# A change to a kernel

A Trainium2 kernel in raw Bass. Each change is traced through the code before it is run; then its result is given, and at the end why.

## The inputs

From the reference program:

~~~python
D_MODEL = 1024
BATCH = 1
SEQ = 2048
DEPTH = 1
GRID_W = 64
CTX_LEN = 256
D_MIX = D_MODEL
D_CONF = D_MIX // 4
D_SC = D_MIX // 4
GLA_HEADS = 4
GLA_DK = D_MIX // 4 // GLA_HEADS
GLA_DV = D_MIX // 2 // GLA_HEADS
GLA_RANK = 16
GLA_TAU = 16.0
GLA_CHUNK = 32
CONF_K = 31
SC_K = 3
N_EXPERTS = 16
EC_FACTOR = 2
D_EXPERT = D_MODEL
EPS = 1e-6
CONF_IN = 2 * D_CONF
GLA_QK = GLA_HEADS * GLA_DK
GLA_V = GLA_HEADS * GLA_DV
SC_IN = 3 * D_SC
OFF_Q = CONF_IN
OFF_K = OFF_Q + GLA_QK
OFF_V = OFF_K + GLA_QK
OFF_AF = OFF_V + GLA_V
OFF_AB = OFF_AF + GLA_RANK
OFF_R = OFF_AB + GLA_RANK
OFF_SC = OFF_R + GLA_V
D_IN = OFF_SC + SC_IN
SPLITS = [OFF_Q, OFF_K, OFF_V, OFF_AF, OFF_AB, OFF_R, OFF_SC]
kernel_name = 'hybrid_conformer_gla_shortconv_ec_moe_dit'
_drawn_inputs = setup_inputs
def setup_inputs(seed: int = 0) -> dict:
    key = jax.random.key(seed)
    ks = jax.random.split(key, 32)
    f32 = jnp.float32
    nrm = lambda k, shape, scale: jax.random.normal(k, shape, f32) * scale
    L = DEPTH
    return {
        'x': nrm(ks[0], (BATCH, SEQ, D_MODEL), 1.0),
        'c': nrm(ks[1], (BATCH, D_MODEL), 1.0),
        'ctx': nrm(ks[2], (BATCH, CTX_LEN, D_MODEL), 1.0),
        'c_ctx': nrm(ks[3], (D_MODEL,), 1.0),
        'ada_w': nrm(ks[4], (L, D_MODEL, 6 * D_MODEL), 0.5 * D_MODEL ** -0.5),
        'ada_b': nrm(ks[5], (L, 6 * D_MODEL), 0.02),
        'norm1_w': 1.0 + nrm(ks[6], (L, D_MODEL), 0.02),
        'norm2_w': 1.0 + nrm(ks[7], (L, D_MODEL), 0.02),
        'w_in': nrm(ks[8], (L, D_MODEL, D_IN), D_MODEL ** -0.5),
        'conf_dw_w': nrm(ks[9], (L, CONF_K, D_CONF), CONF_K ** -0.5),
        'conf_dw_b': nrm(ks[10], (L, D_CONF), 0.02),
        'conf_ln_w': 1.0 + nrm(ks[11], (L, D_CONF), 0.02),
        'conf_ln_b': nrm(ks[12], (L, D_CONF), 0.02),
        'gla_wa_f': nrm(ks[13], (L, GLA_RANK, GLA_QK), GLA_RANK ** -0.5),
        'gla_ba_f': nrm(ks[14], (L, GLA_QK), 0.02),
        'gla_wa_b': nrm(ks[15], (L, GLA_RANK, GLA_QK), GLA_RANK ** -0.5),
        'gla_ba_b': nrm(ks[16], (L, GLA_QK), 0.02),
        'gla_gn_w': 1.0 + nrm(ks[17], (L, GLA_V), 0.02),
        'sc_w': nrm(ks[18], (L, SC_K, D_SC), SC_K ** -0.5),
        'sc_b': nrm(ks[19], (L, D_SC), 0.02),
        'w_out': nrm(ks[20], (L, D_MIX, D_MODEL), D_MIX ** -0.5),
        'router_w': nrm(ks[21], (L, D_MODEL, N_EXPERTS), D_MODEL ** -0.5),
        'exp_w1': nrm(ks[22], (L, N_EXPERTS, D_MODEL, D_EXPERT), D_MODEL ** -0.5),
        'exp_w3': nrm(ks[23], (L, N_EXPERTS, D_MODEL, D_EXPERT), D_MODEL ** -0.5),
        'exp_w2': nrm(ks[24], (L, N_EXPERTS, D_EXPERT, D_MODEL), D_EXPERT ** -0.5),
        'final_norm_w': 1.0 + nrm(ks[25], (D_MODEL,), 0.02),
    }
def setup_inputs(seed=0):
    import zlib
    import numpy as np
    out = dict(_drawn_inputs(seed))
    spreads = {}
    factors = {'ctx': 6.679,
     'c_ctx': 8.0,
     'norm1_w': 6.098,
     'norm2_w': 23.129,
     'conf_dw_b': 64.0,
     'conf_ln_w': 200.0,
     'conf_ln_b': 200.0,
     'gla_wa_f': 3.759,
     'gla_ba_f': 64.0,
     'gla_wa_b': 2.969,
     'gla_ba_b': 64.0,
     'gla_gn_w': 64.0,
     'sc_b': 64.0,
     'final_norm_w': 22.204}
    for name, (base, spread) in spreads.items():
        noise = np.random.default_rng([zlib.crc32(name.encode()), seed]).standard_normal(out[name].shape)
        drawn = base * np.exp(spread * noise) if base else spread * noise
        out[name] = __import__('jax').numpy.asarray(drawn.astype(out[name].dtype))
    for name, factor in factors.items():
        out[name] = (out[name] * factor).astype(out[name].dtype)
    return out
~~~

## The kernel

This version passes the check below. Parts that the changes do not touch are left out, as marked.

~~~python
import math
from contextlib import ExitStack
import concourse.bass as bass
from concourse import mybir
F32 = mybir.dt.float32
F32R = mybir.dt.float32r
BF16 = mybir.dt.bfloat16
I32 = mybir.dt.int32
U32 = mybir.dt.uint32
ALU = mybir.AluOpType
ACT = mybir.ActivationFunctionType
AX = mybir.AxisListType
P = 128
D = 1024
KD = D // P
L = 2048
LC = 256
LT = L + LC
NT = L // P
# ... lines 20 to 23 left out
DCONF = 256
HEADS = 4
DK = 64
DV = 128
# ... lines 28 to 33 left out
NE = 16
CAP = 256
# ... lines 36 to 45 left out
def alloc(nc, stack):
    def sb(name, shape, dt=F32):
        return stack.enter_context(nc.sbuf_tensor(name, shape, dt))
    def ps(name, shape, dt=F32):
        return stack.enter_context(nc.psum_tensor(name, shape, dt))
# ... lines 51 to 53 left out
    def link(ins):
        n[0] += 1
        ins.then_inc(sem, 1)
        eng.wait_ge(sem, n[0])
# ... lines 58 to 61 left out
    for _ in range(4):
# ... lines 63 to 66 left out
def phase_input(nc, v, sem):
    with ExitStack() as st:
        sb, ps = alloc(nc, st)
# ... lines 70 to 110 left out
        with nc.Block() as block:
            @block.sync
            def _(sp):
                for dst, src in loads:
                    sp.dma_start(dst, src).then_inc(s_vec, 16)
                for i in range(18):
                    if i >= 6:
                        g = next(n for n, m in enumerate(groups) if i - 6 in m)
                        sp.wait_ge(s_tp, 8 * (g + 1))
                    sp.dma_start(xb[i % 6][:, :], xsrc(i)).then_inc(s_x[i % 6], 16)
            @block.gpsimd
            def _(pool):
                pool.memset(v.ident[:, :], 0.0).then_inc(s_id, 1)
                pool.memset(v.ones[:, :], 1.0).then_inc(s_id, 1)
                pool.memset(v.epsc[:, :], EPS).then_inc(s_id, 1)
                pool.wait_ge(s_id, 3)
                pool.affine_select(out=v.ident[:, :], in_=v.ident[:, :], compare_op=ALU.not_equal, fill=1.0,
                                   base=0, pattern=[[-1, P]], channel_multiplier=1).then_inc(s_id, 1)
                def store(b):
                    if b < FIRST:
                        return
                    pool.wait_ge(s_mev, b + 1)
                    pool.dma_start(v.mods[:, b * 256:(b + 1) * 256], mrow[b % 8][:, :]).then_inc(s_mst, 16)
                for b in range(NBLK):
                    if b >= 3:
                        store(b - 3)
                    if b >= 3:
                        pool.wait_ge(s_mm, b - 2)
                    pool.dma_start(adaw[b % 3][:, :, :],
                                   v.ada_w[0, :, b * 256:(b + 1) * 256].rearrange("(k p) n -> p k n", p=P)
                                   ).then_inc(s_ada[b % 3], 16)
                for b in range(NBLK - 3, NBLK):
                    store(b)
                pool.wait_ge(s_mst, 16 * (NBLK - FIRST))
            @block.tensor
            def _(pe):
                pe.wait_ge(s_vec, 16 * len(loads))
                pe.wait_ge(s_id, 4)
                nc.tensor.transpose(tpb[0][:, 0:NVR], vrow[0:NVR, :], v.ident[0:NVR, 0:NVR]).then_inc(s_vt, 1)
# ... lines 150 to 181 left out
            def _(act):
                act.wait_ge(s_cols, 1)
                nc.scalar.activation(st1[:, :], v.vcol[:, R_C:R_C + 16], ACT.Exp, scale=-1.0).then_inc(s_sexp, 1)
                def squares(g):
                    for i in groups[g]:
# ... lines 187 to 189 left out
                        nc.scalar.activation(junk[:, :], xb[i % 6][:, :], ACT.Square,
                                             accum_out=ssq[:, i:i + 1]).then_inc(s_sq, 1)
# ... lines 192 to 202 left out
                for g in range(len(groups)):
# ... lines 204 to 208 left out
                    for k in range(KD):
# ... lines 210 to 212 left out
                        nc.scalar.activation(hf[n % 4][:, 0:2 * P], tpb[n % 4][:, 0:2 * P], ACT.Identity,
                                             bias=v.shift1[:, s, k:k + 1], scale=v.scale1[:, s, k:k + 1]
# ... lines 215 to 217 left out
            def _(dve):
# ... lines 219 to 248 left out
                nc.vector.scalar_tensor_tensor(v.scale1[:, :, :], modt[:, :, 8:16], 1.0,
                                               v.vcol[:, R_N1:R_N1 + 8].unsqueeze(1).to_broadcast([P, 2, 8]),
                                               ALU.add, ALU.mult).then_inc(s_mod, 1)
# ... lines 252 to 266 left out
def phase_project(nc, v, sem):
# ... lines 268 to 273 left out
    with ExitStack() as st:
        sb, ps = alloc(nc, st)
# ... lines 276 to 294 left out
        last, sent = [None] * 4, [0] * 4
# ... lines 296 to 306 left out
        with nc.Block() as block:
            @block.sync
            def _(sp):
                for i, (col, kind) in enumerate(tiles):
                    m = width(i)
                    if i >= 2:
                        sp.wait_ge(s_lo, i - 1)
                    sp.dma_start(wraw[i % 2][:, :, 0:m],
                                 v.w_in[0, :, col:col + m].rearrange("(k p) n -> p k n", p=P)
                                 ).then_inc(s_w[i % 2], 16)
            @block.gpsimd
            def _(pool):
                for i, (col, kind) in enumerate(tiles):
                    if kind in "ga":
                        continue
                    for n in range(blocks(i)):
                        _, tok, w = area(n)
                        pool.wait_ge(s_ev, before(i) + n + 1)
                        pool.dma_start(v.uT[col:col + width(i), tok:tok + w], stage[slot_of[i, n]][0:width(i), 0:w]
                                       ).then_inc(s_st[slot_of[i, n]], 16)
                for ch in range(2):
                    pool.wait_ge(s_cv, len(taps))
                    pool.dma_start(v.accT[ch * P:(ch + 1) * P, :], acc[:, ch, :]).then_inc(s_acc, 16)
                pool.wait_ge(s_acc, 32)
                for slot in range(4):
                    pool.wait_ge(s_st[slot], 16 * sent[slot])
# ... lines 333 to 361 left out
            def _(dve):
                done = 0
                for i, (col, kind) in enumerate(tiles):
# ... lines 365 to 375 left out
                    if i >= first_conv + 1:
                        share = -(-len(taps) // (n_tiles - first_conv - 2))
                        for t, ch in taps[done:done + share]:
# ... lines 379 to 382 left out
                            if s == 0:
                                nc.vector.tensor_scalar(acc[:, ch, :], zbuf[:, ch, :], wcol,
                                                        v.vcol[:, R_DWB + ch:R_DWB + ch + 1],
                                                        ALU.mult, ALU.add).then_inc(s_cv, 1)
                            else:
                                dve.wait_ge(s_cv, done - 1)
                                lo, hi = max(0, -s), min(GRID_W, GRID_W - s)
                                nc.vector.scalar_tensor_tensor(a3[:, :, lo:hi], z3[:, :, lo + s:hi + s], wcol,
                                                               a3[:, :, lo:hi], ALU.mult, ALU.add).then_inc(s_cv, 1)
# ... lines 392 to 422 left out
def phase_gla(nc, v, sem):
# ... lines 424 to 431 left out
    with ExitStack() as st:
        sb, ps = alloc(nc, st)
        qd, kd = sb("qd", [P, L]), sb("kd", [P, LT])
        vt = [sb(f"vt{i}", [P, LT]) for i in range(2)]
        k1, q1, kc, q4 = ([sb(f"{n}{i}", [P, L]) for i in range(2)] for n in ("k1", "q1", "kc", "q4"))
# ... lines 437 to 460 left out
        S = {n: sem("c_" + n) for n in (
            "wz", "c0", "c1", "const", "wab", "af0", "af1", "z", "ab", "mn", "l", "ln", "sub", "scn", "mg", "d1", "d2",
            "te", "t", "eg", "e1", "e2", "e3", "e4", "k3", "q1", "k1", "q4", "u", "ue", "fw", "bw", "s", "p",
            "o", "oe", "ost0", "ost1", "al", "k", "q", "v0", "v1")}
# ... lines 465 to 469 left out
        with nc.Block() as block:
            @block.gpsimd
            def _(pool):
# ... lines 473 to 482 left out
                pool.affine_select(out=dg[:, :], in_=dg[:, :], compare_op=ALU.not_equal, fill=2.0,
                                   base=0, pattern=[[-1, P]], channel_multiplier=1).then_inc(S["c1"], 1)
                pool.affine_select(out=m_up[:, :], in_=m_up[:, :], compare_op=ALU.is_ge, fill=0.0,
                                   base=0, pattern=[[-1, P]], channel_multiplier=1).then_inc(S["c1"], 1)
                pool.affine_select(out=m_low[:, :], in_=m_low[:, :], compare_op=ALU.is_gt, fill=0.0,
                                   base=0, pattern=[[1, P]], channel_multiplier=-1).then_inc(S["c1"], 1)
# ... lines 489 to 503 left out
            def _(sp):
                def loads(h):
                    wait(sp, "k1", h)
# ... lines 507 to 540 left out
            def _(pe):
# ... lines 542 to 612 left out
                for h in range(HEADS + 2):
# ... lines 614 to 622 left out
                    if y:
# ... lines 624 to 627 left out
                        pe.wait_ge(S["k1"], g + 1)
# ... lines 629 to 633 left out
            def _(act):
# ... lines 635 to 669 left out
                for h in range(HEADS + 2):
                    x, y, g, b = h < HEADS, 0 < h <= HEADS, h - 1, h % 2
                    for n, (o, w) in enumerate(PIECES):
                        if x:
                            act.wait_ge(S["z"], h * NPC + (n + 1))
                            wait(act, "d2", h)
                            nc.scalar.activation(tmp[:, o:o + w], zb[n % 2][:, 0:w], ACT.Abs,
                                                 bias=v.vcol[:, R_BA + h:R_BA + h + 1]).then_inc(S["ab"], 1)
                        if y:
                            turned(g, n)
                    if x:
                        act.wait_ge(S["ab"], NPC * (h + 1))
                        nc.scalar.activation(tmp[:, :], tmp[:, :], ACT.Exp, scale=-1.0).then_inc(S["l"], 1)
                        act.wait_ge(S["l"], h + 1)
                        nc.scalar.activation(tmp[:, :], tmp[:, :], ACT.Ln, bias=1.0).then_inc(S["ln"], 1)
# ... lines 685 to 695 left out
                    if x:
                        act.wait_ge(S["d2"], h + 1)
                        nc.scalar.activation(k3[b][:, :], k3[b][:, :], ACT.Exp, scale=-1.0 / TAU).then_inc(S["e3"], 1)
                        nc.scalar.activation(eg[b][:, :], mg[:, 1, :], ACT.Exp, scale=1.0 / TAU).then_inc(S["eg"], 1)
# ... lines 700 to 703 left out
                        nc.scalar.activation(k1[b][:, :], k1[b][:, :], ACT.Exp, scale=-1.0 / TAU).then_inc(S["e2"], 1)
# ... lines 705 to 707 left out
            def _(dve):
                def decays(h):
# ... lines 710 to 712 left out
                    for n, (o, w) in enumerate(PIECES):
                        dve.wait_ge(S["ab"], h * NPC + (n + 1))
                        nc.vector.tensor_scalar(a[:, o:o + w], zb[n % 2][:, 0:w], v.vcol[:, R_BA + h:R_BA + h + 1],
                                                0.0, ALU.add, ALU.min).then_inc(S["mn"], 1)
# ... lines 717 to 721 left out
                    nc.vector.tensor_tensor_scan(tmp[DK:P, ::-1], begin[DK:P, :], a[DK:P, ::-1], 0.0,
                                                 ALU.mult, ALU.add).then_inc(S["scn"], 1)
# ... lines 724 to 769 left out
                def finish(h):
# ... lines 771 to 776 left out
                    nc.vector.tensor_tensor(k1[b][:, :], k1[b][:, :], kd[:, LC:], ALU.mult).then_inc(S["k1"], 1)
# ... lines 778 to 792 left out
def phase_mix(nc, v, sem):
# ... lines 794 to 796 left out
    with ExitStack() as st:
        sb, ps = alloc(nc, st)
# ... lines 799 to 803 left out
        bank = [[ps(f"bm{j}{i}", [P, 512]) for i in range(NBK)] for j in range(2)]
        S = {n: sem("m_" + n) for n in ("z", "sc", "w0", "w1", "whi", "wlo", "mean", "xm", "sq", "used", "ms", "ln",
                                        "rs", "scale", "cat", "silu", "gated", "mid", "dl", "short")}
# ... lines 807 to 815 left out
        with nc.Block() as block:
            @block.sync
            def _(sp):
                def gates_in(h):
                    sp.wait_ge(S["cat"], NBK * (h - 1))
                    sp.dma_start(sr[h % 2][:, :], v.uT[OFF_R + h * DV:OFF_R + (h + 1) * DV, LC:]
                                 ).then_inc(s_r[h], 16)
                def w_in(*which):
                    for i in which:
                        k, half = pieces[i]
                        if i >= 2:
                            sp.wait_ge(S["wlo"], i - 1)
                        sp.dma_start(wr[i % 2][:, :], v.w_out[0, k * P:(k + 1) * P, half * HALF:(half + 1) * HALF]
                                     ).then_inc(S[f"w{i % 2}"], 16)
                for ch in range(2):
                    sp.dma_start(v.cat[:, ch, :], v.accT[ch * P:(ch + 1) * P, :]).then_inc(S["z"], 16)
                sp.dma_start(v.cat[:, 2, :], v.oT[0:DV, :]).then_inc(s_o[0], 16)
                w_in(*range(8))
                sp.wait_ge(S["short"], 1)
                for j in (1, 2, 0):
                    r = OFF_SC + j * DCONF + P
                    sp.dma_start(scu[:, j, :], v.uT[r:r + P, LC:]).then_inc(S["sc"], 16)
                w_in(8, 9)
                gates_in(2)
                w_in(*range(10, 14))
                gates_in(3)
                w_in(14, 15)
            @block.gpsimd
            def _(pool):
                def gated(ch):
                    pool.wait_ge(S["sc"], 48 * (ch + 1))
                    pool.tensor_tensor(scu[:, 2, :], scu[:, 2, :], scu[:, 1, :], ALU.mult).then_inc(S["gated"], 1)
                def out(ch):
                    pool.wait_ge(S["mid"], ch + 1)
                    y = v.cat[:, 6 + ch, :]
                    pool.tensor_tensor(y, y, scu[:, 0, :], ALU.mult).then_inc(S["short"], 1)
                for ch in range(2):
                    gated(ch)
                    out(ch)
                pool.wait_ge(S["short"], 2)
            @block.tensor
            def _(pe):
                pe.wait_ge(S["z"], 32)
                for n in range(NBK):
                    for ch in range(2):
                        last = nc.tensor.matmul(bank[1][n][:, :], v.ones[:, :], v.cat[:, ch, cols(n)],
                                                start=(ch == 0), stop=(ch == 1))
                    last.then_inc(S["mean"], 1)
                for i, (g, n, ch) in enumerate(squares):
                    pe.wait_ge(S["sq"], i + 1)
                    if g == 1:
                        pe.wait_ge(S["xm"], n + 1)
                    if g >= 2:
                        pe.wait_ge(S["ln"], (g - 2) * NBK + n + 1)
                    last = nc.tensor.matmul(bank[g % 2][n][:, :], v.ones[:, :], sq[i % 2][:, :],
                                            start=(g > 0 or ch == 0), stop=(g > 0 or ch == 1))
                    last.then_inc(S["used"], 1)
            @block.scalar
            def _(act):
# ... lines 875 to 889 left out
                def root(g):
                    for n in range(NBK):
                        act.wait_ge(S["used"], of_group[g][(n + 1) * len(of_group[g]) // NBK - 1] + 1)
                        if g:
                            act.wait_ge(S["scale"], NBK * (g - 1) + n + 1)
                        nc.scalar.activation(rs[n][:, :], bank[g % 2][n][:, :], ACT.Ln, bias=v.epsc[:, :],
                                             scale=1.0 / (DV if g else DCONF)).then_inc(S["ln"], 1)
                    for n in range(NBK):
                        act.wait_ge(S["ln"], NBK * g + n + 1)
                        nc.scalar.activation(rs[n][:, :], rs[n][:, :], ACT.Exp, scale=-0.5).then_inc(S["rs"], 1)
                for j in (1, 2, 0):
                    r = OFF_SC + j * DCONF
                    act.dma_start(scu[:, j, :], v.uT[r:r + P, LC:]).then_inc(S["sc"], 16)
# ... lines 903 to 916 left out
                for ch in range(2):
                    nc.scalar.activation(v.cat[:, ch, :], v.cat[:, ch, :], ACT.Silu,
                                         bias=v.vcol[:, R_LNB + ch:R_LNB + ch + 1],
                                         scale=v.vcol[:, R_LNW + ch:R_LNW + ch + 1]).then_inc(S["silu"], 1)
                act.wait_ge(S["silu"], 2)
            @block.vector
            def _(dve):
                link = linker(dve, S["dl"])
# ... lines 925 to 930 left out
                def short(ch):
# ... lines 932 to 935 left out
                    link(nc.vector.tensor_scalar(y, xh, w(1), v.vcol[:, R_SCB + ch:R_SCB + ch + 1], ALU.mult, ALU.add))
                    link(nc.vector.scalar_tensor_tensor(y[:, 1:], xh[:, :L - 1], w(0), y[:, 1:], ALU.mult, ALU.add))
                    nc.vector.scalar_tensor_tensor(y[:, :L - 1], xh[:, 1:], w(2), y[:, :L - 1],
                                                   ALU.mult, ALU.add).then_inc(S["mid"], 1)
                for n in range(NBK):
                    dve.wait_ge(S["mean"], n + 1)
                    z = v.cat[:, 0:2, cols(n)]
                    mean = bank[1][n][:, :].unsqueeze(1).to_broadcast([P, 2, NB])
                    nc.vector.scalar_tensor_tensor(z, mean, -1.0 / DCONF, z, ALU.mult, ALU.add).then_inc(S["xm"], 1)
                for g in range(GROUPS):
                    for i in w_of_group[g][:2]:
                        w_low(i)
                    for n in range(NBK):
                        dve.wait_ge(S["rs"], NBK * g + n + 1)
                        if g == 0:
                            z = v.cat[:, 0:2, cols(n)]
                            nc.vector.tensor_tensor(z, z, rs[n][:, :].unsqueeze(1).to_broadcast([P, 2, NB]),
                                                    ALU.mult).then_inc(S["scale"], 1)
                        else:
                            nc.vector.scalar_tensor_tensor(
                                v.cat[:, 1 + g, cols(n)], v.cat[:, 1 + g, cols(n)], v.vcol[:, R_GN + g - 1:R_GN + g],
                                rs[n][:, :], ALU.mult, ALU.mult).then_inc(S["scale"], 1)
                    if g:
                        dve.wait_ge(s_r[g - 1], 16)
                        for n in range(NBK):
                            dve.wait_ge(S["scale"], NBK * g + n + 1)
# ... lines 962 to 968 left out
def phase_out(nc, v, sem):
    with ExitStack() as st:
        sb, ps = alloc(nc, st)
# ... lines 972 to 980 left out
        rw = sb("rw", [P, KD, NE])
        ssq, msq, rst, nt = (sb("o_" + n, [P, NT]) for n in ("ssq", "msq", "rst", "nt"))
        nmax, esum, erec = (sb("o_" + n, [P, NT]) for n in ("nmax", "esum", "erec"))
        by = [ps(f"by{i}", [P, D]) for i in range(2)]
        bt = [ps(f"bt{i}", [P, 512]) for i in range(2)]
        bl = [ps(f"bl{i}", [P, 512]) for i in range(2)]
        S = {n: sem("d_" + n) for n in (
            "m", "ab", "n2", "rw", "x0", "x1", "chi", "clo", "y", "yr",
            "x2", "sq", "h2", "x2s0", "x2s1", "h2s0", "h2s1", "t", "te", "lg", "nm", "ex", "dl")}
        with nc.Block() as block:
# ... lines 991 to 996 left out
            def _(sp):
                for t in range(NT):
                    if t >= 2:
                        sp.wait_ge(S[f"x2s{t % 2}"], 16 * (t // 2))
                    sp.dma_start(xt[t % 2][:, :], v.x[0, t * P:(t + 1) * P, :]).then_inc(S[f"x{t % 2}"], 16)
                    if t >= 1:
                        store(sp, t - 1)
                store(sp, NT - 1)
                for i in range(2):
                    sp.wait_ge(S[f"x2s{i}"], 8 * NT)
                    sp.wait_ge(S[f"h2s{i}"], 8 * NT)
            @block.gpsimd
            def _(pool):
                pool.dma_start(mb[:, :, :], v.mods[0, 2 * D:5 * D].rearrange("(j n) -> j n", n=D)
                               .partition_broadcast(P)).then_inc(S["m"], 16)
                pool.dma_start(ab[:, :, :], v.ada_b[0, 2 * D:5 * D].rearrange("(j n) -> j n", n=D)
                               .partition_broadcast(P)).then_inc(S["ab"], 16)
                pool.dma_start(n2[:, :], v.norm2_w[0].partition_broadcast(P)).then_inc(S["n2"], 16)
                pool.dma_start(rw[:, :, :], v.router_w[0].rearrange("(k p) e -> p k e", p=P)).then_inc(S["rw"], 16)
            @block.tensor
            def _(pe):
                def turn(t):
                    pe.wait_ge(S["h2"], t + 1)
                    for b in range(2):
                        if t >= 1:
                            pe.wait_ge(S["te"], 2 * (t - 1) + b + 1)
                        for j in range(4):
                            k = 4 * b + j
                            last = nc.tensor.transpose(bt[b][:, j * P:(j + 1) * P], h2[t % 2][:, k * P:(k + 1) * P],
                                                       v.ident[:, :])
                        last.then_inc(S["t"], 1)
                def route(t):
# ... lines 1029 to 1033 left out
                    for k in range(KD):
                        last = nc.tensor.matmul(bl[t % 2][:, 0:NE], h2t[:, k, :], rw[:, k, :],
# ... lines 1036 to 1056 left out
            def _(act):
# ... lines 1058 to 1062 left out
                def norm(t):
                    act.wait_ge(S["x2"], t + 1)
                    nc.scalar.activation(h2[t % 2][:, :], xt[t % 2][:, :], ACT.Square,
                                         accum_out=ssq[:, t:t + 1]).then_inc(S["sq"], 1)
# ... lines 1067 to 1072 left out
                def expo(t):
                    act.wait_ge(S["nm"], t + 1)
                    nc.scalar.activation(v.aff[:, t, :], bl[t % 2][:, 0:NE], ACT.Exp, bias=nmax[:, t:t + 1],
                                         accum_out=esum[:, t:t + 1]).then_inc(S["ex"], 1)
# ... lines 1077 to 1092 left out
            def _(dve):
                link = linker(dve, S["dl"])
# ... lines 1095 to 1102 left out
                link(nc.vector.tensor_tensor(mb[:, :, :], mb[:, :, :], ab[:, :, :], ALU.add))
                dve.wait_ge(S["n2"], 16)
                link(nc.vector.scalar_tensor_tensor(mb[:, 2, :], mb[:, 2, :], 1.0, n2[:, :], ALU.add, ALU.mult))
                def soft_max(t):
                    dve.wait_ge(S["lg"], t + 1)
                    nc.vector.tensor_reduce(nmax[:, t:t + 1], bl[t % 2][:, 0:NE], AX.X, ALU.max, negate=True
                                            ).then_inc(S["nm"], 1)
                def normalise(t):
                    dve.wait_ge(S["ex"], t + 1)
                    link(nc.vector.reciprocal(erec[:, t:t + 1], esum[:, t:t + 1]))
                    link(nc.vector.tensor_scalar(v.aff[:, t, :], v.aff[:, t, :], erec[:, t:t + 1], None, ALU.mult))
                for t in range(NT):
# ... lines 1115 to 1121 left out
                    nc.vector.tensor_tensor(xt[t % 2][:, :], xt[t % 2][:, :], yt[:, :], ALU.add).then_inc(S["x2"], 1)
                    dve.wait_ge(S["sq"], t + 1)
                    link(nc.vector.tensor_scalar(msq[:, c], ssq[:, c], 1.0 / D, EPS, ALU.mult, ALU.add))
                    rsqrt(nc, link, rst[:, c], msq[:, c], nt[:, c])
                    link(nc.vector.scalar_tensor_tensor(h2[t % 2][:, :], xt[t % 2][:, :], rst[:, c], mb[:, 2, :],
                                                        ALU.mult, ALU.mult))
                    nc.vector.tensor_tensor(h2[t % 2][:, :], h2[t % 2][:, :], mb[:, 1, :], ALU.add).then_inc(S["h2"], 1)
                    if t >= 2:
                        soft_max(t - 2)
                    if t >= 3:
                        normalise(t - 3)
                soft_max(NT - 2)
                normalise(NT - 3)
                soft_max(NT - 1)
                normalise(NT - 2)
                normalise(NT - 1)
# ... lines 1138 to 1151 stand in the diff
        part, tile0 = sb("part", [P, 1]), sb("tile0", [P, NT])
        hot = [sb(f"hot{i}", [P, NT, CAP], BF16) for i in range(2)]
        lst = sb("lst", [P, NE, 2, 5])
# ... lines 1155 to 1163 stand in the diff
            return ap.unsqueeze(1).to_broadcast(wide)
        with nc.Block() as block:
            @block.sync
            def _(sp):
                for i in range(4):
                    o = 5 * D + i * 256
                    sp.dma_start(adaw[i][:, :, :], v.ada_w[0, :, o:o + 256].rearrange("(k p) n -> p k n", p=P)
                                 ).then_inc(s_ada[i], 16)
# ... lines 1172 to 1177 stand in the diff
                          allow_small_or_imprecise_dtypes=True).then_inc(S["k"], 1)
                pool.iota(part[:, :], pattern=[[0, 1]], base=0, channel_multiplier=1,
                          allow_small_or_imprecise_dtypes=True).then_inc(S["k"], 1)
                pool.iota(tile0[:, :], pattern=[[P, NT]], base=0, channel_multiplier=0,
                          allow_small_or_imprecise_dtypes=True).then_inc(S["k"], 1)
# ... lines 1183 to 1191 stand in the diff
                        last = nc.tensor.matmul(bcnt[:, 0:NE], onesb[:, :], src[:, t, :],
                                                start=(t == 0), stop=(t == NT - 1))
                    last.then_inc(S["c"], 1)
                def ranks(src):
                    nc.tensor.matmul(brank[:, 0:NT * NE], before[:, :], src[:, :, :], start=True, stop=False)
                    for t in range(NT - 1):
                        last = nc.tensor.matmul(brank[:, (t + 1) * NE:NT * NE], onesb[:, :],
# ... lines 1199 to 1207 stand in the diff
                ranks(mask).then_inc(S["rk2"], 1)
                pe.wait_ge(S["sc"], 1)
                for i in range(4):
                    pe.wait_ge(s_ada[i], 16)
                    for k in range(KD):
                        last = nc.tensor.matmul(bgate[i // 2][:, (i % 2) * 256:(i % 2 + 1) * 256], silu_c[:, k, :],
                                                adaw[i][:, k, :], start=(k == 0), stop=(k == KD - 1))
# ... lines 1215 to 1221 stand in the diff
                                                    hot[e % 2][:, t, s * P:(s + 1) * P], val[:, t, e, :],
                                                    start=(t == 0), stop=(t == NT - 1))
                    last.then_inc(S["li"], 1)
            @block.vector
# ... lines 1226 to 1257 stand in the diff
                rank3 = brank[:, 0:NT * NE].rearrange("p (t e) -> p t e", e=NE)
                link(nc.vector.tensor_tensor(t0[:, :, :], rank3, spread(need[:, :]), ALU.is_lt))
                link(nc.vector.tensor_tensor(t0[:, :, :], t0[:, :, :], eq[:, :, :], ALU.mult))
                link(nc.vector.tensor_tensor(gt[:, :, :], gt[:, :, :], t0[:, :, :], ALU.add))
                nc.vector.tensor_copy(mask[:, :, :], gt[:, :, :]).then_inc(S["sel"], 1)
                link(nc.vector.tensor_copy(val[:, :, :, 2], v.aff[:, :, :]))
                link(nc.vector.tensor_tensor(t0[:, :, :], v.aff[:, :, :], val[:, :, :, 2], ALU.subtract))
                link(nc.vector.tensor_copy(val[:, :, :, 3], t0[:, :, :]))
                link(nc.vector.tensor_tensor(val[:, :, :, 4], t0[:, :, :], val[:, :, :, 3], ALU.subtract))
                link(nc.vector.tensor_copy(val[:, :, :, 0], tile0[:, :].unsqueeze(2).to_broadcast(wide)))
                nc.vector.tensor_scalar(val[:, :, :, 1], val[:, :, :, 0], 0.0, part[:, 0:1], ALU.mult, ALU.add
# ... lines 1269 to 1278 stand in the diff
                link(nc.vector.tensor_copy(lst[:, :, :, :], blist[:, 0:NE * 10].rearrange(
                    "p (e s c) -> p e s c", s=2, c=5)))
                link(nc.vector.tensor_tensor(v.tok[:, :, :], lst[:, :, :, 0], lst[:, :, :, 1], ALU.add))
                link(nc.vector.tensor_tensor(v.gate[:, :, :], lst[:, :, :, 2], lst[:, :, :, 3], ALU.add))
                link(nc.vector.tensor_tensor(v.gate[:, :, :], v.gate[:, :, :], lst[:, :, :, 4], ALU.add))
                dve.wait_ge(S["gate"], 1)
                dve.wait_ge(S["b2"], 16)
                for i in range(2):
                    c = slice(i * 512, (i + 1) * 512)
                    last = nc.vector.tensor_tensor(v.gate2[:, c], bgate[i][:, :], bias2[:, c], ALU.add)
                link(last)
def phase_experts(nc, v, sem):
    NI, NR = 24, 4
    FD = KD
    with ExitStack() as st:
        sb, ps = alloc(nc, st)
# ... lines 1295 to 1298 left out
        xt_hi, xt_lo = sb("xt_hi", [P, KD, CAP], F32R), sb("xt_lo", [P, KD, CAP], F32R)
        ht_hi, ht_lo = sb("ht_hi", [P, FD, CAP], F32R), sb("ht_lo", [P, FD, CAP], F32R)
        sil = [sb(f"sil{i}", [P, CAP]) for i in range(2)]
        hft = [sb(f"hft{i}", [P, CAP]) for i in range(2)]
# ... lines 1303 to 1306 left out
        bh = [ps(f"bh{i}", [P, 512]) for i in range(2)]
        bt = [ps(f"ebt{i}", [P, 512]) for i in range(2)]
        by = [ps(f"eby{i}", [P, 512]) for i in range(4)]
        S = {n: sem("e_" + n) for n in (
            "hi", "lo", "pe", "sg", "hf", "hh", "hl", "t", "xh", "xl", "ye", "g0", "g1", "sc0", "sc1", "sf", "gi", "si", "ps", "cy")}
# ... lines 1312 to 1334 left out
        def loop(eng, body):
            body(0, True, False)
            with eng.Fori(1, NE - 1) as e:
                body(e, False, False)
            body(NE - 1, False, True)
        with nc.Block() as block:
            @block.sync
            def _(sp):
                for key in order:
                    load(sp, 0, key)
                with sp.Fori(1, NE) as e:
                    for key in order:
                        sp.wait_ge(S["lo"], e * NI - (NI - 1 - last_item[key]))
                        load(sp, e, key)
            @block.gpsimd
            def _(pool):
                def carry(n):
                    wait(pool, S["cy"], n)
                    pool.tensor_tensor(pause[:, 1:2], pause[:, 0:1], pause[:, 0:1], ALU.add).then_inc(S["cy"], 1)
# ... lines 1354 to 1372 left out
                def scatter(s):
                    pool.indirect_dma_start(out=v.x2d, out_offset=bass.IndirectOffsetOnAxis(ap=sidx[s][:, :], axis=0),
                                            in_=yo[s][:, :], in_offset=None, compute_op=ALU.add
                                            ).then_inc(S[f"sc{s}"], 16)
                pool.memset(pause[:, :], 0.0).then_inc(S["ps"], 1)
                pool.wait_ge(S["ps"], 1)
# ... lines 1379 to 1383 left out
                for s in range(2):
                    pool.wait_ge(S["si"], 2 * NE - 1 + s)
                    pool.wait_ge(S["ye"], 4 * NE - 2 + 2 * s)
                    scatter(s)
                for s in range(2):
                    pool.wait_ge(S[f"sc{s}"], 16 * NE)
            @block.tensor
            def _(pe):
                def turn(e, j):
# ... lines 1393 to 1396 left out
                    for k in range(4):
                        last = nc.tensor.transpose(bt[j % 2][:, k * P:(k + 1) * P],
                                                   xs[s][:, (k0 + k) * P:(k0 + k + 1) * P], v.ident[:, :])
                    last.then_inc(S["t"], 1)
                def body(e, first, last_e):
                    pe.wait_ge(S["xl"], e * 4 + 4)
                    for f in range(FD):
                        wait(pe, S["hf"], e * FD + (f - 1))
                        for m in range(2):
                            n = 2 * f + m
                            pe.wait_ge(S["lo"], e * NI + (n + 1))
                            for k in range(KD):
                                c = slice(k * P, (k + 1) * P)
                                last = mm3(nc, bh[f % 2][:, m * CAP:(m + 1) * CAP], shi[n % NR][:, c], slo[n % NR][:, c],
# ... lines 1411 to 1435 left out
            def _(act):
# ... lines 1437 to 1442 left out
                def silu(e, f):
                    act.wait_ge(S["pe"], e * NI + (2 * f + 2))
                    nc.scalar.activation(sil[f % 2][:, :], bh[f % 2][:, 0:CAP], ACT.Silu).then_inc(S["sg"], 1)
# ... lines 1446 to 1474 left out
            def _(dve):
# ... lines 1476 to 1479 left out
                def hid(e, f):
                    dve.wait_ge(S["sg"], e * FD + (f + 1))
                    nc.vector.tensor_tensor(hft[f % 2][:, :], sil[f % 2][:, :], bh[f % 2][:, CAP:2 * CAP], ALU.mult
# ... lines 1483 to 1493 left out
                def index(dst, e, s, signal):
                    nc.vector.tensor_scalar(dst[s][:, :], v.tok[:, :, s][:, bass.ds(e, 1)], 0.0, None, ALU.add
                                            ).then_inc(signal, 1)
                def result(e, second):
                    dve.wait_ge(S["pe"], e * NI + NI)
                    wait(dve, S["sf"], e)
                    for s in range(2):
                        index(sidx, e, s, S["si"])
                        for half in range(2):
                            w = slice(half * 512, (half + 1) * 512)
                            nc.vector.scalar_tensor_tensor(yo[s][:, w], by[2 * s + half][:, :],
                                                           v.gate[:, :, s][:, bass.ds(e, 1)], v.gate2[:, w],
# ... lines 1506 to 1532 left out
                result(NE - 1, False)
def phase_final(nc, v, sem):
    with ExitStack() as st:
        sb, ps = alloc(nc, st)
        xf = sb("xf", [P, NT, D])
        fw = sb("fw", [P, D])
        junk = ps("fjunk", [P, D])
        ssq, msq, rst, nt = (sb("f_" + n, [P, NT]) for n in ("ssq", "msq", "rst", "nt"))
        s_x = [sem(f"f_x{t}") for t in range(NT)]
        s_fw, s_sq, s_dl, s_y, s_st = (sem("f_" + n) for n in ("fw", "sq", "dl", "y", "st"))
        with nc.Block() as block:
            @block.sync
            def _(sp):
                sp.dma_start(fw[:, :], v.final_norm_w.partition_broadcast(P)).then_inc(s_fw, 16)
                for t in range(NT):
                    sp.dma_start(xf[:, t, :], v.x2d[t * P:(t + 1) * P, :]).then_inc(s_x[t], 16)
                for t in range(NT):
                    sp.wait_ge(s_y, t + 1)
                    sp.dma_start(v.out0[0, t * P:(t + 1) * P, :], xf[:, t, :]).then_inc(s_st, 16)
                sp.wait_ge(s_st, 16 * NT)
            @block.scalar
            def _(act):
                for t in range(NT):
                    act.wait_ge(s_x[t], 16)
                    if t:
                        act.wait_ge(s_sq, t)
                    nc.scalar.activation(junk[:, :], xf[:, t, :], ACT.Square, accum_out=ssq[:, t:t + 1]
                                         ).then_inc(s_sq, 1)
            @block.vector
            def _(dve):
                link = linker(dve, s_dl)
                def roots(g):
                    c = slice(4 * g, 4 * g + 4)
                    dve.wait_ge(s_sq, 4 * g + 4)
                    link(nc.vector.tensor_scalar(msq[:, c], ssq[:, c], 1.0 / D, EPS, ALU.mult, ALU.add))
                    rsqrt(nc, link, rst[:, c], msq[:, c], nt[:, c])
                dve.wait_ge(s_fw, 16)
                for t in range(NT):
                    if t % 4 == 0:
                        roots(t // 4)
                    nc.vector.scalar_tensor_tensor(xf[:, t, :], xf[:, t, :], rst[:, t:t + 1], fw[:, :],
                                                   ALU.mult, ALU.mult).then_inc(s_y, 1)
def trunk_kernel(nc, v, stages):
# ... lines 1576 to 1583 left out
    with ExitStack() as keep:
        sb, ps = alloc(nc, keep)
        v.ident = sb("ident", [P, P])
# ... lines 1587 to 1600 left out
        v.aff = sb("aff", [P, NT, NE])
        v.tok, v.gate = sb("tok", [P, NE, 2]), sb("gate", [P, NE, 2])
# ... lines 1603 to 1619 left out
_OUTS = [((1, 2048, 1024), 'float32')]
_SCRATCH = {'mods': (2, 5 * D), 'uT': (D_IN, LT), 'accT': (2 * P, L), 'oT': (HEADS * DV, L), 'h2d': (L, D), 'x2d': (L, D)}
def kernel(**inputs):
# ... lines 1623 to 1640 left out
    got = tuple(r.results[0][f"out_{i}_dram"] for i in range(len(_OUTS)))
    return got[0]
~~~

## The check

Each version is built for the chip and then run in the instruction-level simulator with its race detector on. The run must end, and the outputs must be finite and agree with the reference within bounds. A version can fail by a data race, a semaphore race, a deadlock, NaN or inf, wrong values, a read of memory that it has not written, or a refusal by the build. The simulator fills memory that was never written with NaN and refuses most reads of bytes that still belong to an earlier tile.

## Change 1, to the kernel above

~~~diff
--- before.py
+++ after.py
@@ -1138,14 +1138,21 @@
 def phase_route(nc, v, sem):
     with ExitStack() as st:
         sb, ps = alloc(nc, st)
-        thr, cand, bit = sb("thr", [P, NE], I32), sb("cand", [P, NE], I32), sb("bit", [P, NE], I32)
-        got = sb("got", [P, NE], I32)
+        afft = sb("afft", [P, 2 * P])
+        thr, cand, bits, inc = sb("thr", [P, 1], I32), sb("cand", [P, 3], I32), sb("bits", [P, 3], I32), sb("inc", [P, 1], I32)
+        part_count = sb("part_count", [P, 3], BF16)
+        got, steps = sb("got", [P, 3]), sb("steps", [P, 1])
+        over = sb("over", [P, 2 * P], BF16)
+        thr_wide, thr_e = sb("thr_wide", [P, P]), sb("thr_e", [P, NE])
+        apart, same = sb("apart", [P, P], I32), sb("same", [P, P], BF16)
         mask = sb("mask", [P, NT, NE], BF16)
         eq = sb("eq", [P, NT, NE], BF16)
         gt = sb("gt", [P, NT, NE])
         need = sb("need", [P, NE])
         t0 = sb("t0", [P, NT, NE])
-        place = sb("place", [P, NT, NE])
+        place, minus = sb("place", [P, NT, NE]), sb("minus", [P, NT, NE])
+        far = [sb(f"far{i}", [P, CAP], BF16) for i in range(2)]
+        TD, TP = 10, 13
         onesb, before = sb("onesb", [P, P], BF16), sb("before", [P, P], BF16)
         slots = sb("slots", [P, CAP], BF16)
         val = sb("val", [P, NT, NE, 5], BF16)
@@ -1155,9 +1162,10 @@
         adaw = [sb(f"r_adaw{i}", [P, KD, 256]) for i in range(4)]
         silu_c, bias2 = sb("silu_c", [P, KD, P]), sb("bias2", [P, D])
         bgate = [ps(f"bgate{i}", [P, 512]) for i in range(2)]
+        bthr = ps("bthr", [P, 512])
         bcnt, brank, blist = ps("bcnt", [P, 512]), ps("brank", [P, 512]), ps("blist", [P, 512])
         S = {n: sem("r_" + n) for n in (
-            "k", "k1", "m", "c", "dl", "e", "rk", "sel", "rk2", "hot", "li", "v", "b2", "sc", "gate")}
+            "k", "k1", "m", "c", "dl", "e", "rk", "sel", "rk2", "hot", "li", "v", "b2", "sc", "gate", "ap", "sm", "at", "pc", "cs", "tw", "tt", "n", "pl", "far", "hot_act", "hot_pool")}
         s_ada = [sem(f"r_ada{i}") for i in range(4)]
         wide = [P, NT, NE]
         def spread(ap):
@@ -1172,6 +1180,7 @@
             @block.gpsimd
             def _(pool):
                 pool.dma_start(bias2[:, :], v.ada_b[0, 5 * D:].partition_broadcast(P)).then_inc(S["b2"], 16)
+                pool.iota(apart[:, :], pattern=[[1, P]], base=P, channel_multiplier=-1).then_inc(S["ap"], 1)
                 pool.memset(onesb[:, :], 1.0).then_inc(S["k"], 1)
                 pool.memset(before[:, :], 1.0).then_inc(S["k"], 1)
                 pool.iota(slots[:, :], pattern=[[1, CAP]], base=1, channel_multiplier=0,
@@ -1183,9 +1192,35 @@
                 pool.wait_ge(S["k"], 5)
                 pool.affine_select(out=before[:, :], in_=before[:, :], compare_op=ALU.is_gt, fill=0.0, base=0,
                                    pattern=[[1, P]], channel_multiplier=-1).then_inc(S["k1"], 1)
+                pool.wait_ge(S["pl"], 1)
+                for e in range(NE):
+                    if e >= 2:
+                        pool.wait_ge(S["li"], e - 1)
+                    for t in range(TD, TP):
+                        pool.tensor_scalar(hot[e % 2][:, t, :], slots[:, :], place[:, t, e:e + 1], None,
+                                           ALU.is_equal).then_inc(S["hot_pool"], 1)
+            @block.scalar
+            def _(act):
+                act.wait_ge(S["k"], 5)
+                act.wait_ge(S["pl"], 1)
+                for e in range(NE):
+                    if e >= 2:
+                        act.wait_ge(S["li"], e - 1)
+                    for t in range(TP, NT):
+                        i = e * (NT - TP) + t - TP
+                        if i >= 2:
+                            act.wait_ge(S["hot_act"], i - 1)
+                        nc.scalar.activation(far[i % 2][:, :], slots[:, :], ACT.Abs, bias=minus[:, t, e:e + 1]
+                                             ).then_inc(S["far"], 1)
+                        act.wait_ge(S["far"], i + 1)
+                        nc.scalar.activation(hot[e % 2][:, t, :], far[i % 2][:, :], ACT.Relu, bias=1.0, scale=-1.0
+                                             ).then_inc(S["hot_act"], 1)
             @block.tensor
             def _(pe):
-                pe.wait_ge(S["k1"], 1)
+                for i in range(2):
+                    last = nc.tensor.transpose(bthr[:, i * P:(i + 1) * P],
+                                               v.aff[:, 8 * i:8 * i + 8, :].rearrange("p t e -> p (t e)"), v.ident[:, :])
+                last.then_inc(S["at"], 1)
                 def count(src, ready, n):
                     pe.wait_ge(ready, n)
                     for t in range(NT):
@@ -1199,9 +1234,15 @@
                                                 src[:, t:t + 1, :].to_broadcast([P, NT - 1 - t, NE]),
                                                 start=False, stop=(t == NT - 2))
                     return last
-                with pe.Fori(0, 30) as i:
-                    count(mask, S["m"], i + 1)
-                count(mask, S["m"], 31)
+                pe.wait_ge(S["sm"], 1)
+                with pe.Fori(0, 15) as i:
+                    pe.wait_ge(S["pc"], i * 3 + 3)
+                    nc.tensor.matmul(bcnt[:, 0:3], same[:, :], part_count[:, :], start=True, stop=True
+                                     ).then_inc(S["cs"], 1)
+                pe.wait_ge(S["tw"], 1)
+                nc.tensor.transpose(bthr[:, 0:P], thr_wide[:, :], v.ident[:, :]).then_inc(S["tt"], 1)
+                pe.wait_ge(S["k1"], 1)
+                count(mask, S["m"], 1)
                 pe.wait_ge(S["e"], 1)
                 ranks(eq).then_inc(S["rk"], 1)
                 pe.wait_ge(S["sel"], 1)
@@ -1215,7 +1256,9 @@
                 last.then_inc(S["gate"], 1)
                 pe.wait_ge(S["v"], 1)
                 for e in range(NE):
-                    pe.wait_ge(S["hot"], NT * (e + 1))
+                    pe.wait_ge(S["hot"], TD * (e + 1))
+                    pe.wait_ge(S["hot_pool"], (TP - TD) * (e + 1))
+                    pe.wait_ge(S["hot_act"], (NT - TP) * (e + 1))
                     for s in range(2):
                         for t in range(NT):
                             last = nc.tensor.matmul(blist[:, (2 * e + s) * 5:(2 * e + s) * 5 + 5],
@@ -1226,32 +1269,45 @@
             def _(dve):
                 nc.vector.tensor_copy(silu_c[:, :, :], v.scol[:, :, 0:1].to_broadcast([P, KD, P])).then_inc(S["sc"], 1)
                 dve.wait_ge(S["k"], 5)
-                nc.vector.memset(thr[:, :], 0).then_inc(S["dl"], 1)
-                nc.vector.memset(bit[:, :], 1 << 29).then_inc(S["dl"], 1)
-                dve.wait_ge(S["dl"], 2)
-                with dve.Fori(0, 30) as i:
-                    base = i * 3 + 2
-                    nc.vector.tensor_tensor(cand[:, :], thr[:, :], bit[:, :], ALU.bitwise_or).then_inc(S["dl"], 1)
-                    dve.wait_ge(S["dl"], base + 1)
-                    nc.vector.tensor_tensor(mask[:, :, :], v.aff[:, :, :], spread(cand[:, :].bitcast(F32)),
-                                            ALU.is_ge).then_inc(S["m"], 1)
-                    nc.vector.tensor_scalar(bit[:, :], bit[:, :], 1, None, ALU.logical_shift_right)
-                    dve.wait_ge(S["c"], i + 1)
-                    nc.vector.tensor_scalar(got[:, :], bcnt[:, 0:NE], CAP - 0.5, None, ALU.is_ge).then_inc(S["dl"], 1)
-                    dve.wait_ge(S["dl"], base + 2)
-                    nc.vector.memset(need[:, 0:1], 0.0)
-                    nc.vector.copy_predicated(thr[:, :], got[:, :], cand[:, :]).then_inc(S["dl"], 1)
-                    dve.wait_ge(S["dl"], base + 3)
-                n = [92]
+                n = [0]
                 def link(ins):
                     n[0] += 1
                     ins.then_inc(S["dl"], 1)
                     dve.wait_ge(S["dl"], n[0])
-                tf = spread(thr[:, :].bitcast(F32))
+                dve.wait_ge(S["ap"], 1)
+                link(nc.vector.tensor_scalar(apart[:, :], apart[:, :], NE - 1, None, ALU.bitwise_and))
+                nc.vector.tensor_scalar(same[:, :], apart[:, :], 0.0, None, ALU.is_equal).then_inc(S["sm"], 1)
+                dve.wait_ge(S["at"], 1)
+                nc.vector.tensor_copy(afft[:, :], bthr[:, 0:2 * P])
+                for j in range(3):
+                    nc.vector.memset(bits[:, j:j + 1], (j + 1) << 28)
+                link(nc.vector.memset(thr[:, :], 0))
+                with dve.Fori(0, 15) as i:
+                    nc.vector.tensor_tensor(cand[:, :], bits[:, :], thr[:, 0:1].to_broadcast([P, 3]), ALU.bitwise_or
+                                            ).then_inc(S["n"], 1)
+                    dve.wait_ge(S["n"], i * 4 + 1)
+                    for j in range(3):
+                        nc.vector.tensor_scalar(over[:, :], afft[:, :], cand[:, j:j + 1].bitcast(F32), None,
+                                                ALU.is_ge, ALU.add, accum_out=part_count[:, j:j + 1]
+                                                ).then_inc(S["pc"], 1)
+                    dve.wait_ge(S["cs"], i + 1)
+                    nc.vector.tensor_scalar(got[:, :], bcnt[:, 0:3], CAP - 0.5, None, ALU.is_ge, ALU.add,
+                                            accum_out=steps[:, :]).then_inc(S["n"], 1)
+                    dve.wait_ge(S["n"], i * 4 + 2)
+                    nc.vector.tensor_tensor(inc[:, :], bits[:, 0:1], steps[:, :], ALU.mult).then_inc(S["n"], 1)
+                    dve.wait_ge(S["n"], i * 4 + 3)
+                    nc.vector.tensor_tensor(thr[:, :], thr[:, :], inc[:, :], ALU.bitwise_or)
+                    nc.vector.tensor_scalar(bits[:, :], bits[:, :], 2, None, ALU.logical_shift_right
+                                            ).then_inc(S["n"], 1)
+                    dve.wait_ge(S["n"], i * 4 + 4)
+                nc.vector.tensor_copy(thr_wide[:, :], thr[:, 0:1].bitcast(F32).to_broadcast([P, P])).then_inc(S["tw"], 1)
+                dve.wait_ge(S["tt"], 1)
+                link(nc.vector.tensor_copy(thr_e[:, :], bthr[:, 0:NE]))
+                tf = spread(thr_e[:, :])
                 nc.vector.tensor_tensor(mask[:, :, :], v.aff[:, :, :], tf, ALU.is_gt).then_inc(S["m"], 1)
                 nc.vector.tensor_tensor(gt[:, :, :], v.aff[:, :, :], tf, ALU.is_gt)
                 nc.vector.tensor_tensor(eq[:, :, :], v.aff[:, :, :], tf, ALU.is_equal).then_inc(S["e"], 1)
-                dve.wait_ge(S["c"], 31)
+                dve.wait_ge(S["c"], 1)
                 link(nc.vector.tensor_scalar(need[:, :], bcnt[:, 0:NE], -1.0, float(CAP), ALU.mult, ALU.add))
                 dve.wait_ge(S["rk"], 1)
                 dve.wait_ge(S["e"], 1)
@@ -1269,10 +1325,11 @@
                                         ).then_inc(S["v"], 1)
                 dve.wait_ge(S["rk2"], 1)
                 link(nc.vector.scalar_tensor_tensor(place[:, :, :], rank3, 1.0, gt[:, :, :], ALU.add, ALU.mult))
+                nc.vector.tensor_scalar(minus[:, :, :], place[:, :, :], -1.0, None, ALU.mult).then_inc(S["pl"], 1)
                 for e in range(NE):
                     if e >= 2:
                         dve.wait_ge(S["li"], e - 1)
-                    for t in range(NT):
+                    for t in range(TD):
                         nc.vector.tensor_scalar(hot[e % 2][:, t, :], slots[:, :], place[:, t, e:e + 1], None,
                                                 ALU.is_equal).then_inc(S["hot"], 1)
                 dve.wait_ge(S["li"], NE)
~~~

### Trace

1. The hunks in order, all in `phase_route`.
 - Buffers: `bit` and the wide `thr`/`cand`/`got` go. `afft`, `bits`, `inc`, `part_count`, `steps`, `over`, `thr_wide`, `thr_e`, `apart`, `same`, `minus` and `far` come. `TD, TP = 10, 13`.
 - PSUM gains `bthr`; twelve semaphores are added.
 - Pool: an `apart` iota, then `hot` tiles 10 to 12.
 - Scalar: a new block for `hot` tiles 13 to 15.
 - PE: two transposes of `v.aff`, 15 count matmuls, a transpose of `thr_wide`, and three waits before each list.
 - DVE: a 15-trip search with three candidates, `thr_e`, `minus`, and `hot` tiles 0 to 9.

2. Layout. `v.aff[:, 8 * i:8 * i + 8, :]` is [128, 128], so its transpose puts pair (t, e) on partition (t mod 8)*16 + e. The two halves fill `bthr` columns 0:128 and 128:256, which is 1 KiB of a bank. The copy to `afft` waits for `at` >= 1, on the last transpose; matmuls complete in order. PSUM holds `bgate` x2, `bthr`, `bcnt`, `brank` and `blist`: six banks of eight.

3. Group matrix. `apart` is 128 + j - p, between 1 and 255. AND with 15 is zero exactly when j and p share an expert. DVE waits `ap` >= 1, links the AND, then writes `same` with `sm`. PE waits `sm` before the loop. Each `bcnt` row therefore sums the 8 partitions of its expert, each covering 256 values: all 2048 tokens.

4. Can bf16 spoil the counts? A partition counts at most 256, and every integer to 256 fits bf16's eight significant bits. The PE sums in fp32. The values are exact. Whether the builder objects to a bf16 `accum_out` is not decided by any printed line; the Trainium skill does not say. This remains a build risk.

5. Search arithmetic. Trip 0: `bits` = 1, 2, 3 << 28 and `thr` = 0. `steps` counts passing candidates; the counts are monotone, so it is the largest passing digit. `inc = bits[:, 0:1] * steps` is at most 3 << 28, exact in fp32. Trip 7 uses bits 14 and 15; trip 14 uses bits 0 and 1. Fifteen trips cover bits 0 to 29, enough for affinities up to 1.0 (0x3F800000). The result matches the old 30-bit search.

6. Loop semaphores. `n` increments at `cand`, `got`, `inc` and the shift: four per trip. The waits are i*4 + 1 to 4. Trip 0 waits for 1, 2, 3, 4; trip 7 for 29 to 32; trip 14 for 57 to 60. `pc` rises by three: PE waits for 3, 24 and 45. `cs` reaches 1, 8 and 15, and DVE waits for the same. No circular wait appears.

7. Reuse across PE and DVE. Is `part_count` rewritten while PE reads it? DVE has waited `cs` >= i + 1 first. Is `bcnt` rewritten while `got` reads it? The next matmul needs the next `pc`, issued after DVE waited for `got`'s `n`. Both close. The OR into `thr` has no increment, but the following shift does, and DVE waits on that; the initial `afft` copy and `bits` memsets likewise precede the linked `thr` memset on the same queue.

8. `over` is written by three consecutive `tensor_scalar` instructions per trip, with no wait between them. Does that race? Its bytes are never read. All three writes are the same shape, from one DVE, whose queue the Trainium skill's VectorE page calls strict FIFO, with the next op held until the pipe drains; the same page warns that this does not make a read-after-write visible. No such read of `over` occurs, and the columns of `part_count` are disjoint. Final contents cannot affect an output. Between trips, the `cs` wait depends on all three through `pc`. `phase_final` does wait `s_sq` between writes of its `junk`, so a strict detector could report this write-after-write. It remains possible, not established.

9. Threshold spread. `thr_wide[p, j]` is `thr[p]`; its transpose gives `bthr[j, p] = thr[p]`, and columns 0:16 are experts 0 to 15 on every partition. The bank's earlier reader, `afft`, finished before `tw`, which PE awaits. `thr_e` is linked after `tt`. Then `m` becomes 1 and PE's `count(mask, S["m"], 1)` agrees; `c` >= 1 agrees with the one remaining count. PE now waits `k1` later, but still before `onesb` and `before` are first read; the earlier matmuls use `same` and `v.ident`.

10. Selection split. `place` is linked, then `minus` raises `pl`; Pool and Scalar wait for it. Both have waited `k` >= 5, so `slots` is present. All read `place` or `minus` only afterwards. Each expert gives 10 `hot`, 3 `hot_pool` and 3 `hot_act`: PE waits for 10/3/3 at e = 0, 80/24/24 at e = 7, 160/48/48 at e = 15. From e = 2 every producer waits `li` >= e - 1, so `hot[e % 2]` has been consumed.

11. Scalar values: |slot - place| is an integer up to 256, exact in bf16; Relu(1 - that) is 1 at equality and 0 elsewhere. Unselected tokens have place 0 against slots from 1, giving 0. `far`: i = 0 and 1 are free, i = 2 waits `hot_act` >= 1, i = 24 waits for 23, i = 47 for 46. The read of i - 2 is complete, and the second activation waits `far` >= i + 1. Pool touches only SBUF, which is legal.

12. No printed line gives a certain failure. Ranked residual risks are the repeated discard writes to `over` in step 8, then the bf16 accumulator output in step 4. The riskiest new cross-engine access is `part_count` reuse, closed by `dve.wait_ge(S["cs"], i + 1)`. The forecast is that the version passes.

Verdict before the run: it passes the check (chance of passing: 64 in 100).

### Result

The version failed with a data race.

~~~text
RaceCondition: Single-core race (core 0)
WRITE(over) without proper synchronization with prior op WRITE(over) which is DVE instruction #1329, but this WRITE is only synchronized with DVE instructions through #1328.
Prior Instruction I-9625 : DVE TensorScalarPtr wait:S[r_n]>=R[DVE_tmp_9622] out=[dt.bfloat16@over_set:[[256, 128], [1, 256]], dt.bfloat16@part_count_set:[[3, 128], [1, 1]]] in=[dt.float32@afft_set:[[256, 128], [1, 256]], dt.float32@cand_set:[[3, 128], [1, 1]]] op0=AluOpType.is_ge reverse0=False op1=AluOpType.add reverse1=False apply_transpose=False is_tensor_scalar_addr=False is_scalar_tensor_tensor=False is_tensor_tensor_scan=False negate_second_output=False  update:S[r_pc]++1
Current Instruction I-9626 : DVE TensorScalarPtr out=[dt.bfloat16@over_set:[[256, 128], [1, 256]], dt.bfloat16@part_count_set+1:[[3, 128], [1, 1]]] in=[dt.float32@afft_set:[[256, 128], [1, 256]], dt.float32@cand_set+1:[[3, 128], [1, 1]]] op0=AluOpType.is_ge reverse0=False op1=AluOpType.add reverse1=False apply_transpose=False is_tensor_scalar_addr=False is_scalar_tensor_tensor=False is_tensor_tensor_scan=False negate_second_output=False  update:S[r_pc]++1
~~~

## Trying a fix

Step 8 found this fault. The message's I-9625 and I-9626 are its writes of `over` for `part_count` columns 0 and 1; #1329 is the prior write, #1328 the sync limit. A repair can order consecutive writes; waiting on `pc` does so without more SBUF.

~~~diff
--- before.py
+++ after.py
@@ -1288,4 +1288,6 @@
                     dve.wait_ge(S["n"], i * 4 + 1)
                     for j in range(3):
+                        if j:
+                            dve.wait_ge(S["pc"], i * 3 + j)
                         nc.vector.tensor_scalar(over[:, :], afft[:, :], cand[:, j:j + 1].bitcast(F32), None,
                                                 ALU.is_ge, ALU.add, accum_out=part_count[:, j:j + 1]
~~~

In trip 0 the second and third writes wait for `pc` at 1 and 2, in trip 14 for 43 and 44, each reached by the write before. Across trips, `cs` and `n` already order the third write before the next first one. PE's waits and all totals stay unchanged, so no deadlock arises. What remains is a later fault hidden by this stop, in the loop's arithmetic or the split of `hot`; the printed waits there close. Chance of passing: 85 in 100.

The patched version passed the check.

The run confirms that order between the three writes of `over` is enough for the check; the patched version was not run on a chip. The waits on `pc` cure the fault for the check and leave the search and its split as the change made them. They give up any overlap of the second and third counts of a trip with the one before. The printed code shows no second place to mend.

## Why change 1 failed

The deciding rule comes from the check's message: two DVE writes of the same bytes need an order, which a wait or an explicit drain supplies, even when nothing reads the bytes. Before the change each trip wrote `mask` once, and `dve.wait_ge(S["c"], i + 1)` stood before the next trip's write. Nothing printed reads `over`, and the counts go to separate columns of `part_count`, so the order of its writes cannot change an output.

On a chip. Only the checker objects to this; by the code and the pages no harm to the result on a chip follows (not run).

The trace in hindsight. Step 8 found the exact pair of writes and asked the right question, then closed it with "Final contents cannot affect an output" and left the report as "possible, not established". That answers whether an output changes, but the check fails a version by a data race as well as by wrong values. The printed code already treated such writes as needing order: `phase_final` waits `act.wait_ge(s_sq, t)` before rewriting `junk`, a fact that step 8 cited. The new loop had no such wait, so step 12 should have ranked the fault as certain and not as a residual risk.

Step 8's appeal to strict FIFO order, words that stand on the PSUM and TensorE pages and not on the VectorE page it names, gave no completion wait. The Trainium skill's VectorE page also limits the drain that the step relied on: a next op that is not held starts earlier. Step 4's concern about a bf16 accumulator output was no fault: the patched version keeps `part_count` in BF16 and passed. The loop counts of step 6 stand.

To carry over. When an accumulating instruction is issued several times in a row for its `accum_out`, check its discarded main output as well: this race detector reports repeated unwaited writes of it on one engine, even if nothing reads it.
